# Sample-tile split-precision projections with high and low halves stacked in one stationary operand, for the input and output matmuls

A Trainium2 kernel in raw Bass, reviewed for correctness before it was run.

## The reference

~~~python
import jax, jax.numpy as jnp
from jax import lax
import numpy as np
D_MODEL = 1024
BATCH = 1
SEQ = 512
DEPTH = 2
DEC_BATCH = 8
DEC_SEQ = 8
PAST_LEN = 2048
PAGE_SIZE = 128
D_MIX = D_MODEL
RET_HEADS = 4
RET_DK = D_MIX // 2 // RET_HEADS
RET_DV = RET_DK
RET_WIDTH = RET_HEADS * RET_DV
RET_CHUNK = 128
MLA_HEADS = 4
MLA_NOPE = 128
MLA_ROPE = 64
MLA_DV = (D_MIX - RET_WIDTH) // MLA_HEADS
MLA_WIDTH = MLA_HEADS * MLA_DV
Q_RANK = 384
KV_RANK = 256
MLA_SCALE = (MLA_NOPE + MLA_ROPE) ** -0.5
ATTN_BLOCK = 128
ROPE_BASE = 10000.0
EPS = 1e-6
GN_EPS = 1e-5
NEG_INF = -1e30
IN_COLS = 2 * RET_HEADS * RET_DK + 2 * RET_WIDTH + Q_RANK + KV_RANK + MLA_ROPE + MLA_WIDTH
kernel_name = "hymba_retention_mla_decode_step"
def _split_points():
    sizes = (RET_HEADS * RET_DK, RET_HEADS * RET_DK, RET_WIDTH, RET_WIDTH,
             Q_RANK, KV_RANK, MLA_ROPE, MLA_WIDTH)
    return tuple(int(v) for v in np.cumsum(sizes)[:-1])
def rmsnorm(x, w):
    xf = x.astype(jnp.float32)
    y = xf * lax.rsqrt(jnp.mean(xf * xf, axis=-1, keepdims=True) + EPS)
    return (y * w.astype(jnp.float32)).astype(x.dtype)
def rope_cos_sin(pos, dim):
    inv = ROPE_BASE ** (-(jnp.arange(0, dim, 2, dtype=jnp.float32) / dim))
    ang = pos.astype(jnp.float32)[:, None] * inv[None, :]
    return jnp.cos(ang), jnp.sin(ang)
def apply_rope(x, cos, sin):
    xf = x.astype(jnp.float32)
    half = xf.shape[-1] // 2
    x1, x2 = xf[..., :half], xf[..., half:]
    return jnp.concatenate([x1 * cos - x2 * sin, x2 * cos + x1 * sin], axis=-1).astype(x.dtype)
def head_groupnorm(o, w):
    mu = jnp.mean(o, axis=-1, keepdims=True)
    d = o - mu
    var = jnp.mean(d * d, axis=-1, keepdims=True)
    return d * lax.rsqrt(var + GN_EPS) * w.astype(jnp.float32).reshape(RET_HEADS, RET_DV)
def retention_scan(q, k, v, s0, chunk):
    b, t, h, _ = q.shape
    dv = v.shape[-1]
    n = t // chunk
    log_g = jnp.log1p(-jnp.exp2(-5.0 - jnp.arange(h, dtype=jnp.float32)))
    i = jnp.arange(chunk, dtype=jnp.float32)
    diff = i[:, None] - i[None, :]
    intra = jnp.where(diff >= 0, jnp.exp(log_g[:, None, None] * jnp.maximum(diff, 0.0)), 0.0)
    q_dec = jnp.exp(log_g[None, :] * (i[:, None] + 1.0))
    k_dec = jnp.exp(log_g[None, :] * (chunk - 1.0 - i[:, None]))
    s_dec = jnp.exp(log_g * chunk)
    def to_chunks(a):
        return a.reshape(b, n, chunk, h, a.shape[-1]).transpose(1, 0, 2, 3, 4)
    def step(s, xs):
        qc, kc, vc = xs
        a = jnp.einsum('bihd,bjhd->bhij', qc, kc) * intra
        o = jnp.einsum('bhij,bjhe->bihe', a, vc)
        o = o + jnp.einsum('bihd,bhde->bihe', qc, s) * q_dec[None, :, :, None]
        s = s * s_dec[None, :, None, None] + jnp.einsum(
            'bjhd,bjhe->bhde', kc * k_dec[None, :, :, None], vc)
        return s, o
    s, o = lax.scan(step, s0, (to_chunks(q), to_chunks(k), to_chunks(v)))
    o = o.transpose(1, 0, 2, 3, 4).reshape(b, t, h, dv)
    return o, s
def mla_keys_values(c, p):
    lead = c.shape[:-1]
    kn = rmsnorm((c @ p['w_kb']).reshape(*lead, MLA_HEADS, MLA_NOPE), p['kn_w'])
    v = (c @ p['w_vb']).reshape(*lead, MLA_HEADS, MLA_DV)
    return kn, v
def mla_softmax(qn, qp, kn, kp, v, mask):
    s = jnp.einsum('bqhd,bkhd->bhqk', qn, kn) + jnp.einsum('bqhd,bkd->bhqk', qp, kp)
    s = jnp.where(mask, s.astype(jnp.float32) * MLA_SCALE, NEG_INF)
    pr = jax.nn.softmax(s, axis=-1).astype(v.dtype)
    return jnp.einsum('bhqk,bkhd->bqhd', pr, v)
def mla_attend_prompt(qn, qp, c, kpe, p):
    b, t = c.shape[:2]
    kn, v = mla_keys_values(c, p)
    nb = t // ATTN_BLOCK
    def blocks(a):
        return a.reshape(b, nb, ATTN_BLOCK, *a.shape[2:]).swapaxes(0, 1)
    k_pos = jnp.arange(t)
    def one(xs):
        qn_b, qp_b, blk = xs
        q_pos = blk * ATTN_BLOCK + jnp.arange(ATTN_BLOCK)
        mask = k_pos[None, :] <= q_pos[:, None]
        return mla_softmax(qn_b, qp_b, kn, kpe, v, mask)
    o = lax.map(one, (blocks(qn), blocks(qp), jnp.arange(nb)))
    return o.swapaxes(0, 1).reshape(b, t, MLA_HEADS, MLA_DV)
def mla_attend_sample(qn, qp, c, kpe, p, cache_ckv, cache_kpe, page_table, layer):
    past = page_table.shape[1] * PAGE_SIZE
    t = c.shape[1]
    def one(xs):
        pt, qn_s, qp_s, c_s, kpe_s = xs
        c_all = jnp.concatenate([cache_ckv[layer, pt].reshape(-1, KV_RANK).astype(c_s.dtype), c_s], axis=0)
        kp_all = jnp.concatenate([cache_kpe[layer, pt].reshape(-1, MLA_ROPE).astype(kpe_s.dtype), kpe_s], axis=0)
        kn, v = mla_keys_values(c_all[None], p)
        q_pos = past + jnp.arange(t)
        mask = jnp.arange(c_all.shape[0])[None, :] <= q_pos[:, None]
        return mla_softmax(qn_s[None], qp_s[None], kn, kp_all[None], v, mask)[0]
    return lax.map(one, (page_table, qn, qp, c, kpe))
def layer_forward(x, pos, p, ret_s0, ret_chunk, attend):
    b, t, _ = x.shape
    h = rmsnorm(x, p['norm_w'])
    z = h @ p['w_in']
    q_r, k_r, v_r, g_r, q_lat, c_raw, kpe_raw, g_a = jnp.split(z, _split_points(), axis=-1)
    cos_r, sin_r = rope_cos_sin(pos, RET_DK)
    q_r = apply_rope(q_r.reshape(b, t, RET_HEADS, RET_DK).astype(jnp.float32), cos_r[:, None, :], sin_r[:, None, :])
    k_r = apply_rope(k_r.reshape(b, t, RET_HEADS, RET_DK).astype(jnp.float32), cos_r[:, None, :], sin_r[:, None, :]) * (RET_DK ** -0.5)
    v_r = v_r.reshape(b, t, RET_HEADS, RET_DV).astype(jnp.float32)
    o_r, s_new = retention_scan(q_r, k_r, v_r, ret_s0.astype(jnp.float32), ret_chunk)
    o_r = head_groupnorm(o_r, p['ret_gn_w']).reshape(b, t, RET_WIDTH).astype(x.dtype) * jax.nn.silu(g_r)
    q = (rmsnorm(q_lat, p['q_a_norm_w']) @ p['w_qb']).reshape(b, t, MLA_HEADS, MLA_NOPE + MLA_ROPE)
    cos_a, sin_a = rope_cos_sin(pos, MLA_ROPE)
    qn = rmsnorm(q[..., :MLA_NOPE], p['qn_w'])
    qp = apply_rope(rmsnorm(q[..., MLA_NOPE:], p['qp_w']), cos_a[:, None, :], sin_a[:, None, :])
    c = rmsnorm(c_raw, p['kv_a_norm_w'])
    kpe = apply_rope(rmsnorm(kpe_raw, p['kp_w']), cos_a, sin_a)
    o_a = attend(qn, qp, c, kpe, p).reshape(b, t, MLA_WIDTH) * jax.nn.silu(g_a)
    y = jnp.concatenate([o_r, o_a], axis=-1) @ p['w_out']
    return x + y, c, kpe, s_new.astype(x.dtype)
def setup_inputs(seed: int = 0) -> dict:
    key = jax.random.key(seed)
    ks = jax.random.split(key, 24)
    f32 = jnp.float32
    n_pages = PAST_LEN // PAGE_SIZE
    n_used = DEC_BATCH * n_pages
    n_pool = n_used + n_used // 4
    def nrm(k, shape, scale):
        return jax.random.normal(k, shape, f32) * scale
    def gain(k, n):
        return 1.0 + 0.02 * jax.random.normal(k, (DEPTH, n), f32)
    page_table = jax.random.permutation(ks[0], n_pool)[:n_used].reshape(DEC_BATCH, n_pages).astype(jnp.int32)
    return {
        "x_prompt": nrm(ks[1], (BATCH, SEQ, D_MODEL), 1.0),
        "x_sample": nrm(ks[2], (DEC_BATCH, DEC_SEQ, D_MODEL), 1.0),
        "cache_ckv": nrm(ks[3], (DEPTH, n_pool, PAGE_SIZE, KV_RANK), 1.0),
        "cache_kpe": nrm(ks[4], (DEPTH, n_pool, PAGE_SIZE, MLA_ROPE), 1.0),
        "state_ret": nrm(ks[5], (DEPTH, DEC_BATCH, RET_HEADS, RET_DK, RET_DV), 0.5),
        "page_table": page_table,
        "norm_w": gain(ks[6], D_MODEL),
        "w_in": nrm(ks[7], (DEPTH, D_MODEL, IN_COLS), D_MODEL ** -0.5),
        "q_a_norm_w": gain(ks[8], Q_RANK),
        "w_qb": nrm(ks[9], (DEPTH, Q_RANK, MLA_HEADS * (MLA_NOPE + MLA_ROPE)), Q_RANK ** -0.5),
        "qn_w": gain(ks[10], MLA_NOPE),
        "qp_w": gain(ks[11], MLA_ROPE),
        "kv_a_norm_w": gain(ks[12], KV_RANK),
        "kp_w": gain(ks[13], MLA_ROPE),
        "w_kb": nrm(ks[14], (DEPTH, KV_RANK, MLA_HEADS * MLA_NOPE), KV_RANK ** -0.5),
        "kn_w": gain(ks[15], MLA_NOPE),
        "w_vb": nrm(ks[16], (DEPTH, KV_RANK, MLA_HEADS * MLA_DV), KV_RANK ** -0.5),
        "ret_gn_w": gain(ks[17], RET_WIDTH),
        "w_out": nrm(ks[18], (DEPTH, D_MIX, D_MODEL), D_MIX ** -0.5),
    }
def reference(x_prompt, x_sample, cache_ckv, cache_kpe, state_ret, page_table,
              norm_w, w_in, q_a_norm_w, w_qb, qn_w, qp_w, kv_a_norm_w, kp_w,
              w_kb, kn_w, w_vb, ret_gn_w, w_out):
    b_p, t_p, _ = x_prompt.shape
    t_s = x_sample.shape[1]
    past = page_table.shape[1] * PAGE_SIZE
    pos_p = jnp.arange(t_p, dtype=jnp.int32)
    pos_s = past + jnp.arange(t_s, dtype=jnp.int32)
    ret_zero = jnp.zeros((b_p, RET_HEADS, RET_DK, RET_DV), jnp.float32)
    hp, hs = x_prompt, x_sample
    ckv_p, kpe_p, ret_p, ckv_s, kpe_s, ret_s = [], [], [], [], [], []
    for l in range(DEPTH):
        p = {"norm_w": norm_w[l], "w_in": w_in[l], "q_a_norm_w": q_a_norm_w[l], "w_qb": w_qb[l],
             "qn_w": qn_w[l], "qp_w": qp_w[l], "kv_a_norm_w": kv_a_norm_w[l], "kp_w": kp_w[l],
             "w_kb": w_kb[l], "kn_w": kn_w[l], "w_vb": w_vb[l], "ret_gn_w": ret_gn_w[l], "w_out": w_out[l]}
        hp, c1, k1, s1 = layer_forward(hp, pos_p, p, ret_zero, RET_CHUNK, mla_attend_prompt)
        attend_s = lambda qn, qp, c, kpe, pp, _l=l: mla_attend_sample(
            qn, qp, c, kpe, pp, cache_ckv, cache_kpe, page_table, _l)
        hs, c2, k2, s2 = layer_forward(hs, pos_s, p, state_ret[l], t_s, attend_s)
        ckv_p.append(c1); kpe_p.append(k1); ret_p.append(s1)
        ckv_s.append(c2); kpe_s.append(k2); ret_s.append(s2)
    return (hp, hs, jnp.stack(ckv_p), jnp.stack(kpe_p), jnp.stack(ret_p),
            jnp.stack(ckv_s), jnp.stack(kpe_s), jnp.stack(ret_s))
_drawn_inputs = setup_inputs
def setup_inputs(seed=0):
    import zlib
    import numpy as np
    out = dict(_drawn_inputs(seed))
    spreads = {}
    factors = {'cache_ckv': 2.788,
     'cache_kpe': 5.388,
     'q_a_norm_w': 8.0,
     'qn_w': 8.0,
     'qp_w': 8.0,
     'kv_a_norm_w': 2.865,
     'kp_w': 2.754,
     'kn_w': 8.0,
     'ret_gn_w': 4.887}
    for name, (base, spread) in spreads.items():
        noise = np.random.default_rng([zlib.crc32(name.encode()), seed]).standard_normal(out[name].shape)
        drawn = base * np.exp(spread * noise) if base else spread * noise
        out[name] = __import__('jax').numpy.asarray(drawn.astype(out[name].dtype))
    for name, factor in factors.items():
        out[name] = (out[name] * factor).astype(out[name].dtype)
    return out
~~~

## The kernel before

This version passed the check below.

Parts that the change does not touch are left out, as marked.

~~~python
import numpy as np
import concourse.bass as bass
from concourse import mybir
from concourse.alu_op_type import AluOpType as ALU
FP32 = mybir.dt.float32
FP32R = mybir.dt.float32r
INT32 = mybir.dt.int32
ACT = mybir.ActivationFunctionType
AX = mybir.AxisListType
P = 128
DEPTH, D, SEQ = 2, 1024, 512
NB, NT = 8, 8
PAGE, NPAGE, POOL = 128, 16, 160
H, DK = 4, 128
ROPE, QR, KVR = 64, 384, 256
TILES = SEQ // P + 1
S_TILE = TILES - 1
ST = NB * NT
TOK = SEQ + ST
DC = D // P
KC = KVR // P
QC = QR // P
HW = H * DK
C_K, C_V, C_GR, C_QL = HW, 2 * HW, 3 * HW, 4 * HW
C_C = C_QL + QR
C_KPE = C_C + KVR
C_GA = C_KPE + ROPE
H0 = 2 * D
COLS = C_GA + HW
NG = 8
GW = COLS // NG
OG = (0, 344, 684, 1024)
SCALE = float((DK + ROPE) ** -0.5)
EPS, GN_EPS, NEG = 1e-6, 1e-5, -1e30
PAIRS = NPAGE // 2
HALF = NPAGE // 2
QUARTERS = 4
QPAGES = NPAGE // QUARTERS
KT = NPAGE + 1
HQ = H * NT
LOG_G = np.log1p(-np.exp2(-5.0 - np.arange(H, dtype=np.float32))).astype(np.float32)
def rows(t):
    return ST if t == S_TILE else P
def constants():
# ... lines 45 to 69 left out
    parts = [("ident", np.eye(P)), ("ones", np.ones((P, P))), ("causal", causal), ("future", future),
             ("step_mask", step_mask), ("new_mask", new_mask), ("own", own), ("cos_r", cr), ("sin_r", sr),
             ("cos_a", ca), ("sin_a", sa), ("decay", decay), ("chunk_decay", chunk_decay),
             ("neg_half", np.full((P, 1), -0.5)), ("key_mean", np.tile([[1.0 / DK, EPS]], (P, 1)))]
# ... lines 74 to 80 left out
CONST, PLACE = constants()
def build(nc, x_prompt, x_sample, cache_ckv, cache_kpe, state_ret, page_table, norm_w, w_in, q_a_norm_w,
# ... lines 83 to 103 left out
    qkn_w = place("qkn_w", [P, 1])
    wqb = place("wqb", [P, QC, H * (DK + ROPE)])
    wkb = place("wkb", [P, KC, HW])
    wq_hi = place("wq_hi", [P, KC, HQ + HW + HQ], FP32R)
    wq_lo = place("wq_lo", [P, KC, HQ + HW + HQ], FP32R)
    wvb = place("wvb", [P, KC, HW])
    pages = place("pages", [1, NB * NPAGE], INT32)
    stat = place("stat", [P, 64])
    rstat = place("rstat", [P, 64])
    pool_tmp = place("pool_tmp", [P, 64])
    A0 = base[0]
    at = [A0]
    hT_hi = place("hT_hi", [P, DC, TOK], FP32R, at)
    hT_lo = place("hT_lo", [P, DC, TOK], FP32R, at)
    raw = place("raw", [P, 4, 2, GW], FP32, at)
    W_HI1 = at[0] + 4 * DC * GW
    w_hi = place("w_hi", [P, 2, DC, GW], FP32R, at)
    w_lo = place("w_lo", [P, 2, DC, GW], FP32R, at)
    assert at[0] <= nc.sbuf_usable_end, at[0]
    at = [A0]
    qt32 = place("qt32", [P, KC, NB, H, NT], FP32, at)
    qt_hi = place("qt_hi", [P, KC, NB, H, NT], FP32R, at)
    qt_lo = place("qt_lo", [P, KC, NB, H, NT], FP32R, at)
    qp_s = place("qp_s", [P, NB, 2, H, NT], FP32, at)
    s_new = place("s_new", [P, NB, H, NT], FP32, at)
    olat = place("olat", [P, KC, H, ST], FP32, at)
    c_new = place("c_new", [P, KVR], FP32, at)
    D0 = at[0]
    V = place("V", [P, TILES - 1, HW], FP32, at)
# ... lines 133 to 138 left out
    KPE_AT = at[0]
# ... lines 140 to 155 left out
    S_AT = at[0]
    S = place("S", [P, H, DK], FP32, at)
# ... lines 158 to 168 left out
    END = nc.sbuf_usable_end // 64 * 64
    S0_AT = END - 4 * H * NB * DK
    QK_AT = S0_AT - 2 * 4 * 2 * HW
# ... lines 172 to 175 left out
    KP_AT = S0_AT - 4 * NPAGE * ROPE
# ... lines 177 to 192 left out
    mdiag = place("mdiag", [HQ, HQ], FP32, at)
    den = place("den", [P, HQ], FP32, at)
    rden = place("rden", [HQ, 1], FP32, at)
    on_s = place("on_s", [HQ, KVR], FP32, at)
    N0 = OG[1] - OG[0]
    at[0] = max(at[0], W_HI1)
    wout0 = place("wout0", [P, 4, 2, N0], FP32, at)
    assert at[0] <= W_HI1 + 4 * DC * GW, (at[0], W_HI1)
    kpT = place("kpT", [P, 2, P], FP32, at)
    Ssc = place("Ssc", [P, 2, KT, HQ], FP32, at)
    Tn = place("Tn", [P, HALF, HQ], FP32, at)
    assert at[0] <= KP_AT, (at[0], KP_AT)
    ps = nc.alloc_psum_tensor("ps", [P, 8, 512], FP32)
    layer_sems = []
    def sem(name, per_layer=True):
        s = nc.alloc_semaphore(name)
        if per_layer:
            layer_sems.append(s)
        return s
    NBLK = H * S_TILE
    STEPS = (2, 5, 8, 11, 14, NBLK + 1)
    def mix_tile(k):
        return S_TILE if k == 0 else k - 1
    engines = ("tensor", "scalar", "vector", "gpsimd")
    arrived = {n: sem("arrived_" + n, False) for n in engines}
    go = {n: sem("go_" + n, False) for n in engines}
    const_in, pages_in = sem("const_in", False), sem("pages_in", False)
    x_in = [sem(f"x_in{t}", False) for t in range(TILES)]
    norm_in, wsmall_in, xold_in, s0_in, wout0_in = (sem(n) for n in
        ("norm_w_in", "wsmall_in", "xold_in", "s0_in", "wout0_in"))
# ... lines 223 to 246 left out
    ks_kept, qs_ps, qs_kept, vm_ok, up_ps, up_ok, up_scaled = (sem(n) for n in
        ("step_keys_kept", "step_read_in_psum", "step_read_kept", "step_v_masked", "step_update_in_psum",
         "step_state_added", "step_state_scaled"))
    sc_ps, sc_max, p_ok, pT_ps, pT_kept, po_ps, po_ok = (sem(n) for n in
        ("attn_scores_in_psum", "attn_max_ready", "attn_probs_ready", "attn_probs_turned",
         "attn_probs_kept", "attn_out_in_psum", "attn_y_ready"))
    c_turned, c_hi_ok, c_lo_ok, kp_turned, kpT_ok, kk_ps, kk_sq, kk_kept, kk_ss, kk_rs = (sem(n) for n in
        ("page_latents_turned", "page_hi_kept", "page_lo_kept", "page_kpe_turned", "page_kpe_kept",
         "page_keys_in_psum", "page_keys_squared", "page_scores_kept", "page_keys_summed", "page_inv_root"))
    qs_ok, rp_ps, rp_kept, ds_ok, m1_ok, m1_turned, m2_ok, mb_ps, sh_ok, pr_ok = (sem(n) for n in
        ("sequence_queries_beside_w", "rotary_scores_in_psum", "rotary_scores_kept", "half_scores_ready",
         "max_over_tiles", "max_turned", "max_diagonal", "max_spread", "scores_shifted", "probs_ready"))
    den_ok, den_ps, pv_ps, pv_all, on_ok, ot_ps, pv_ok = (sem(n) for n in
        ("denominators_summed", "denominators_turned", "latents_attended_a_quarter", "latents_attended", "latents_divided",
         "attended_turned", "attended_kept"))
    dy_ps, dy_ok = sem("decode_v_in_psum"), sem("decode_y_ready")
    y_ready, y_turned, y_hi, y_lo, out_ps, x_new = (sem(n) for n in
        ("y_ready", "y_turned", "y_hi_kept", "y_lo_kept", "out_in_psum", "x_new_ready"))
    late_sems = [stage, out_done, norm_in, wsmall_in, xold_in, wout0_in, w_hi_ok, w_lo_ok,
                 y_ready, y_turned, y_hi, y_lo, out_ps, x_new] + raw_in
    OUTS = 8
    X_OUTS = 6
    SMALL = 10
    def stage_end(eng, k):
        eng.drain()
        eng.sem_inc(stage, 1)
        eng.wait_ge(stage, len(engines) * (k + 1))
    def layer_end(eng, name):
        eng.drain()
        eng.sem_inc(arrived[name], 1)
        eng.wait_ge(go[name], 1)
        eng.sem_clear(go[name])
# ... lines 279 to 283 left out
    def _(sp):
# ... lines 285 to 287 left out
        w_out_t = w_out.rearrange("l (c p) n -> l p c n", p=P)
        def spread(dst, src, l, n, done):
            row = src[l:l + 1, :] if isinstance(l, int) else src[bass.ds(l, 1), :]
            sp.dma_start(dst, row.to_broadcast((P, n))).then_inc(done, 16)
        def load_norm(l):
            spread(norm_b[:, :], norm_w, l, D, norm_in)
        def load_w_in(l):
            for k in range(4):
                sp.dma_start(raw[:, k, :, :], w_in_t[l][:, 2 * k:2 * k + 2, 0:GW]).then_inc(raw_in[k], 16)
        def load_small(l):
            spread(gn_b[:, :], ret_gn_w, l, HW, wsmall_in)
# ... lines 299 to 305 left out
            for dst, w in ((wqb, w_qb), (wkb, w_kb), (wvb, w_vb)):
                sp.dma_start(dst[:, :, :], w.rearrange("l (c p) n -> l p c n", p=P)[l]).then_inc(wsmall_in, 16)
        def load_x(t):
            src = x_sample.rearrange("b t d -> (b t) d") if t == S_TILE else x_prompt[0, t * P:(t + 1) * P, :]
# ... lines 310 to 319 left out
        for g in range(3):
            cols = slice(OG[g], OG[g + 1])
            sp.dma_start(y_prompt[0, :, cols], x_prompt[0, :, cols]).then_inc(x_out, 16)
            sp.dma_start(ys_t[:, cols], x_sample.rearrange("b t d -> (b t) d")[:, cols]).then_inc(x_out, 16)
        sp.wait_ge(pages_in, 16)
        with sp.Fori(0, DEPTH) as L:
            def layer(ap):
                return ap[L]
            with sp.Fori(1, NG) as g:
                for k in range(4):
                    sp.wait_ge(w_lo_ok, g * 4 + (k - 3))
                    sp.dma_start(raw[:, k, :, :],
                                 layer(w_in_t)[:, 2 * k:2 * k + 2, bass.ds(g * GW, GW)]).then_inc(raw_in[k], 16)
            sp.wait_ge(stage, 4 * 1)
            for h in range(H):
# ... lines 335 to 337 left out
            sp.dma_start(ckv_p[bass.ds(L, 1), 0, :, :].rearrange("l (t p) k -> p (l t) k", p=P),
                           z[:, 0:S_TILE, C_C:C_C + KVR]).then_inc(out_done, 16)
            sp.dma_start(kpe_p[bass.ds(L, 1), 0, :, :].rearrange("l (t p) k -> p (l t) k", p=P),
                           kpe[:, 0:S_TILE, :]).then_inc(out_done, 16)
            sp.dma_start(ckv_s[bass.ds(L, 1), :, :, :].rearrange("l b t k -> (l b t) k"),
                           zc(S_TILE, C_C, KVR)).then_inc(out_done, 16)
            sp.dma_start(kpe_s[bass.ds(L, 1), :, :, :].rearrange("l b t k -> (l b t) k"),
                           kpe[0:ST, S_TILE, :]).then_inc(out_done, 16)
            for h in range(H):
                sp.wait_ge(up_scaled, h + 1)
# ... lines 348 to 355 left out
            def load_seq(seq, b, wait, quarters=range(QUARTERS)):
                for k in quarters:
                    numbers = [load_page(seq, b, k * QPAGES + n) for n in range(QPAGES)]
                    if wait is not None:
                        sp.wait_ge(pv_ps, wait * QUARTERS + (k + 1))
                    for n, v in enumerate(numbers):
# ... lines 362 to 367 left out
            load_seq(0, 0, None, range(0, 2))
            sp.wait_ge(s_ok, S_TILE)
            sp.dma_start(ret_p[bass.ds(L, 1), 0, :, :, :].rearrange("l h k e -> k (l h) e"),
                         S[:, :, :]).then_inc(state_out, 16)
            load_seq(0, 0, None, range(2, QUARTERS))
            sp.wait_ge(stage, 4 * 3)
            load_seq(1, 1, None)
            sp.wait_ge(x_out, 16 * X_OUTS)
            sp.sem_clear(x_out)
            sp.dma_start(z[:, 0:S_TILE, 0:D], yp_t).then_inc(xold_in, 16)
            sp.dma_start(z[0:ST, S_TILE, 0:D], ys_t).then_inc(xold_in, 16)
            sp.wait_ge(state_out, 16)
            for k in range(4):
# ... lines 381 to 385 left out
            for g in range(1, 3):
                for k in range(4):
                    if g == 2:
                        sp.wait_ge(w_lo_ok, 4 * (NG + g - 1) + k + 1)
                    n = OG[g + 1] - OG[g]
                    sp.dma_start(raw[:, k, :, 0:n], layer(w_out_t)[:, 2 * k:2 * k + 2, OG[g]:OG[g + 1]])\
                        .then_inc(raw_in[k], 16)
            nxt = sp.snap(1 - L)
            load_norm(nxt)
# ... lines 395 to 398 left out
            for k in range(4):
                sp.wait_ge(w_lo_ok, 4 * (NG + 2) + k + 1)
            load_w_in(nxt)
            for g in range(3):
                cols = slice(OG[g], OG[g + 1])
                sp.wait_ge(x_new, (g + 1) * TILES)
                sp.dma_start(yp_t[:, :, cols], z[:, 0:S_TILE, cols]).then_inc(x_out, 16)
                sp.dma_start(ys_t[:, cols], z[0:ST, S_TILE, cols]).then_inc(x_out, 16)
            sp.wait_ge(out_done, 16 * OUTS)
            sp.wait_ge(norm_in, 16 * 2)
            sp.wait_ge(wsmall_in, 16 * 2 * SMALL)
            for k in range(4):
                sp.wait_ge(raw_in[k], 16 * (NG + 3))
            for n in engines:
                sp.wait_ge(arrived[n], 1)
# ... lines 414 to 419 left out
            for k in range(4):
                sp.sem_inc(raw_in[k], 16)
            for n in engines:
                sp.sem_inc(go[n], 1)
        sp.wait_ge(x_out, 16 * X_OUTS)
    @block.tensor
    def _(pe):
        def product(out, lhs, rhs, first, last):
            (a_hi, a_lo), (b_hi, b_lo) = lhs, rhs
            pe.matmul(out, a_hi, b_hi, start=first, stop=False)
            pe.matmul(out, a_hi, b_lo, start=False, stop=False)
            return pe.matmul(out, a_lo, b_hi, start=False, stop=last)
        def turn_tile(t, src, n_src, done, lo):
            n = rows(t)
            pe.wait_ge(n_src, t + 1)
            for half in range(2):
                u = 2 * t + half
                if u >= 3:
                    pe.wait_ge(lo, u - 2)
                for c in range(4):
                    m = pe.transpose(ps[:, 5 + u % 3, c * P:c * P + n], src(t, 4 * half + c), ident[0:n, 0:n])
                m.then_inc(done, 1)
        def first_group(turn, tile_product):
            turn(0)
            for t in range(TILES):
                if t + 1 < TILES:
                    turn(t + 1)
                tile_product(t)
        pe.wait_ge(const_in, 16)
        with pe.Fori(0, DEPTH) as L:
            def tile_product(g, par, t, first):
                n = rows(t)
                if first:
                    pe.wait_ge(x_lo, 2 * (t + 1))
                else:
                    pe.wait_ge(z_kept, g * TILES + (t - TILES + 1))
                for c in range(DC):
                    m = product(ps[0:n, t, 0:GW],
                                (hT_hi[:, c, t * P:t * P + n], hT_lo[:, c, t * P:t * P + n]),
                                (w_hi[:, par, c, :], w_lo[:, par, c, :]), c == 0, c == DC - 1)
                m.then_inc(z_in_psum, 1)
            def group(g, par, first):
                pe.wait_ge(w_lo_ok, g * 4 + 4)
                for t in range(TILES):
                    tile_product(g, par, t, first)
            def first_product(t):
                if t == 0:
                    pe.wait_ge(w_lo_ok, 4)
                tile_product(0, 0, t, True)
            first_group(lambda t: turn_tile(t, lambda t, c: zc(t, H0 + c * P, P), x_normed, x_turned, x_lo),
                        first_product)
            group(1, 1, False)
            with pe.Fori(1, NG // 2) as i:
                group(i * 2, 0, False)
                group(i * 2 + 1, 1, False)
# ... lines 475 to 678 left out
            CUT = (HQ + HW) // 2
# ... lines 680 to 717 left out
            O_MT, O_MB, O_PV, O_DEN, O_T = 0, P, P + HQ, P + HQ + KVR, P + HQ + KVR + 1
# ... lines 719 to 768 left out
            with pe.Fori(1, NB // 2) as i:
                sequence(i * 2 - 1, 1, i, i + 1, False, False)
                sequence(i * 2, 0, i + 1, i + 1, False, False)
            sequence(NB - 1, 1, NB // 2, None, False, True)
            tail_max_turn(NB - 1)
            tail_max_spread(NB - 1)
            tail_attend(NB - 1, 1)
            tail_den(NB - 1)
            tail_turn(NB - 1)
            pe.wait_ge(pv_ok, NB)
            for h in range(H):
                for c in range(KC):
                    m = pe.matmul(ps[0:ST, 0, h * DK:(h + 1) * DK], olat[:, c, h, :], wvb[:, c, h * DK:(h + 1) * DK],
                                  start=c == 0, stop=c == KC - 1)
            m.then_inc(dy_ps, 1)
            stage_end(pe, 3)
            def out_product(g, t):
                n, n_cols = rows(t), OG[g + 1] - OG[g]
                if t == 0:
                    pe.wait_ge(w_lo_ok, 4 * NG + 4 * (g + 1))
                if g:
                    pe.wait_ge(x_new, TILES * (g - 1) + t + 1)
                else:
                    pe.wait_ge(y_lo, 2 * (t + 1))
                for c in range(DC):
                    m = product(ps[0:n, t, 0:n_cols],
                                (hT_hi[:, c, t * P:t * P + n], hT_lo[:, c, t * P:t * P + n]),
                                (w_hi[:, g % 2, c, 0:n_cols], w_lo[:, g % 2, c, 0:n_cols]), c == 0, c == DC - 1)
                m.then_inc(out_ps, 1)
            first_group(lambda t: turn_tile(t, lambda t, c: zc(t, (C_GR if c < 4 else C_GA) + (c % 4) * P, P),
                                            y_ready, y_turned, y_lo),
                        lambda t: out_product(0, t))
            for g in range(1, 3):
                for t in range(TILES):
                    out_product(g, t)
            layer_end(pe, "tensor")
    @block.scalar
    def _(act):
        def keep_hi(t, turned, kept, scale):
            n = rows(t)
            for half in range(2):
                u = 2 * t + half
                act.wait_ge(turned, u + 1)
                act.activation(hT_hi[:, 4 * half:4 * half + 4, t * P:t * P + n],
                               ps[:, 5 + u % 3, :].rearrange("p (c n) -> p c n", c=4)[:, :, 0:n],
                               ACT.Copy, scale=scale).then_inc(kept, 1)
        act.wait_ge(const_in, 16)
        act.wait_ge(cleared, 1)
        with act.Fori(0, DEPTH) as L:
            def square_x(t):
                act.wait_ge(x_in[t], 16)
                act.activation(zc(t, D, D), zc(t, 0, D), ACT.Square, accum_out=stat[0:rows(t), t:t + 1])
                act.drain()
                act.sem_inc(x_sq, 1)
            def split(g, par, first):
                for k in range(4):
                    if k == 0 and not first:
                        act.wait_ge(z_in_psum, (g - 1) * TILES)
                    act.wait_ge(raw_in[k], 16 * (g + 1))
                    act.activation(w_hi[:, par, 2 * k:2 * k + 2, :], raw[:, k, :, :], ACT.Copy).then_inc(w_hi_ok, 1)
            square_x(0)
            split(0, 0, True)
            square_x(1)
            square_x(2)
            for t in range(TILES):
                keep_hi(t, x_turned, x_hi, 1.0)
                if t + 3 < TILES:
                    square_x(t + 3)
            split(1, 1, True)
            with act.Fori(1, NG // 2) as i:
                split(i * 2, 0, False)
                split(i * 2 + 1, 1, False)
            for t in range(TILES):
                n = rows(t)
                act.wait_ge(z_kept, (NG - 2) * TILES + t + 1)
                for k, (c0, w) in enumerate(((C_QL, QR), (C_C, KVR), (C_KPE, ROPE))):
                    act.activation(ps[0:n, 5 + k, 0:w], zc(t, c0, w), ACT.Square,
                                   accum_out=stat[0:n, k * 8 + t:k * 8 + t + 1]).then_inc(lat_sq, 1)
                act.drain()
            stage_end(act, 0)
            act.wait_ge(wsmall_in, 16 * SMALL)
            act.wait_ge(wkbT_ps, 1)
            act.activation(wkbT[:, :, :].rearrange("p h (c k) -> p (h c k)", c=KC),
                           ps[:, 6:8, :].rearrange("p b n -> p (b n)"), ACT.Copy).then_inc(wkbT_kept, 1)
            act.activation(wq_hi[:, :, HQ:HQ + HW], wkb[:, :, :], ACT.Copy).then_inc(wkb_hi_ok, 1)
            def gates(t):
                n = rows(t)
                if t >= 2:
                    act.wait_ge(gate_ok, t - 1)
                for k, c0 in enumerate((C_GR, C_GA)):
                    m = act.activation(gate[0:n, t % 2, k * HW:(k + 1) * HW], zc(t, c0, HW), ACT.Tanh, scale=0.5)
                m.then_inc(gate_tanh, 1)
            act.wait_ge(qkn_ok, 1)
            def keep_latents(t):
# ... lines 863 to 866 left out
                act.activation(qlT[:, t % 2, :, 0:n],
                               ps[:, 0, 0:QC * P].rearrange("p (c n) -> p c n", c=QC)[:, :, 0:n],
                               ACT.Copy).then_inc(lat_kept, 1)
                act.activation(kpeT[:, t * P:t * P + n], ps[0:ROPE, 0, QC * P:QC * P + n], ACT.Copy)\
                    .then_inc(lat_kept, 1)
                act.activation(cT[:, :, t * P:t * P + n],
                               ps[:, 1, 0:KC * P].rearrange("p (c n) -> p c n", c=KC)[:, :, 0:n],
                               ACT.Copy).then_inc(lat_kept, 1)
            def post_a(t):
                n = rows(t)
# ... lines 877 to 884 left out
                if t < S_TILE:
                    act.activation(V[:, t, :], ps[:, 7, :], ACT.Copy).then_inc(v_kept, 1)
            def post_b(t):
                n = rows(t)
                act.wait_ge(q_turned, t + 1)
                act.activation(qnT[:, :, t * P:t * P + n],
                               ps[:, 4, :].rearrange("p (h n) -> p h n", h=H)[:, :, 0:n],
                               ACT.Copy, scale=qkn_w[:, 0:1]).then_inc(q_kept, 1)
                act.activation(qpT[:, :, t * P:t * P + n],
                               ps[0:ROPE, 5, :].rearrange("p (h n) -> p h n", h=H)[:, :, 0:n],
# ... lines 895 to 901 left out
                else:
# ... lines 903 to 905 left out
                    act.activation(knT[:, :, t * P:(t + 1) * P],
                                   ps[:, 4, :].rearrange("p (h n) -> p h n", h=H), ACT.Copy).then_inc(k_kept, 1)
            keep_latents(0)
            for t in range(TILES + 1):
# ... lines 910 to 918 left out
            for c in range(KC):
                act.activation(qt32[:, c, :, :, :].rearrange("p b h q -> p h b q"),
                               ps[:, 0, c * H * ST:(c + 1) * H * ST].rearrange("p (h b q) -> p h b q", h=H, b=NB),
                               ACT.Copy).then_inc(absorb_kept, 1)
            act.drain()
            act.activation(qt_hi[:, :, :, :, :].rearrange("p c b h q -> p (c b h q)"),
# ... lines 925 to 927 left out
            def ret_keep(k):
# ... lines 929 to 932 left out
                act.activation(qkT[:, :, 0:n], ps[:, 0:2, :].rearrange("p b (h n) -> p (b h) n", h=H)[:, :, 0:n],
                               ACT.Copy).then_inc(r_kept, 1)
            def step_scale(h):
                act.wait_ge(up_ok, h + 1)
                act.activation(S0[:, h, :, :], S0[:, h, :, :], ACT.Copy, scale=float(np.exp(NT * np.float64(LOG_G[h]))))\
                    .then_inc(up_scaled, 1)
            def attn_step(n):
# ... lines 940 to 945 left out
                act.activation(pr[:, 0:(i + 1) * P], ps[:, 4 + n % 2, 0:(i + 1) * P], ACT.Exp,
                               bias=mx[:, n, 1:2], scale=SCALE, accum_out=mx[:, n, 2:3]).then_inc(p_ok, 1)
                act.wait_ge(pT_ps, n + 1)
                if n >= 1:
                    act.wait_ge(po_ps, n)
                act.activation(prT[:, 0:(i + 1) * P], ps[:, 6, 0:(i + 1) * P], ACT.Copy).then_inc(pT_kept, 1)
            for n in range(STEPS[0]):
                attn_step(n)
            ret_keep(0)
            act.wait_ge(roped, 1)
            act.activation(ks[0:ST, :, :], qk[0:ST, 0, H:2 * H, :], ACT.Copy).then_inc(ks_kept, 1)
            act.wait_ge(qs_ps, 1)
            act.activation(oT[:, :, :].rearrange("p h n -> p (h n)"), ps[:, 0, 0:H * ST], ACT.Copy).then_inc(qs_kept, 1)
            for k in range(TILES):
                n0 = STEPS[k]
# ... lines 961 to 970 left out
            def keep_pair(n, q, first):
# ... lines 972 to 977 left out
                act.wait_ge(kp_turned, n + 1)
                act.activation(kpT[:, par, :], ps[:, 5, 0:P], ACT.Copy).then_inc(kpT_ok, 1)
            def square_pair(n, seq, b, q, first):
                CUT = (HQ + HW) // 2
                if not first:
                    act.wait_ge(kk_ss, n - 1)
                for j in range(2):
# ... lines 985 to 987 left out
                    src = ps[:, 1 + 2 * j, 0:HQ] if b == 0 else ps[:, 2 + 2 * j, CUT - HQ:CUT]
                    act.activation(nope[:, b, 2 * q + j, :], src, ACT.Copy).then_inc(kk_kept, 1)
                act.wait_ge(rp_ps, n + 1)
                act.activation(rot[:, b, 2 * q:2 * q + 2, :].rearrange("p n c -> p (n c)"), ps[:, 6, 0:2 * HQ],
                               ACT.Copy).then_inc(rp_kept, 1)
            def tail_exp(s, b):
                act.wait_ge(sh_ok, s + 1)
                act.activation(Pr[:, b, :, :], Ssc[:, b, :, :], ACT.Exp, scale=SCALE).then_inc(pr_ok, 1)
            def sequence(seq, b, first, last):
                for q in range(PAIRS):
# ... lines 998 to 1013 left out
            def split_out(g):
# ... lines 1015 to 1017 left out
                for k in range(4):
                    if k == 0 and g == 1:
                        act.wait_ge(w_lo_ok, 4 * (NG + 1))
                    if k == 0 and g == 2:
                        act.wait_ge(out_ps, TILES)
                    if g:
                        act.wait_ge(raw_in[k], 16 * (NG + g))
                    act.activation(w_hi[:, g % 2, 2 * k:2 * k + 2, 0:n],
                                   raw[:, k, :, 0:n] if g else wout0[:, k, :, :], ACT.Copy).then_inc(w_hi_ok, 1)
            split_out(0)
            for t in range(TILES):
                keep_hi(t, y_turned, y_hi, 0.5)
            split_out(1)
            split_out(2)
            layer_end(act, "scalar")
    @block.vector
    def _(dve):
        def keep_lo(t, turned, hi, kept, scale):
            n = rows(t)
            for half in range(2):
                u = 2 * t + half
                dve.wait_ge(turned, u + 1)
                dve.wait_ge(hi, u + 1)
                dst = (slice(None), slice(4 * half, 4 * half + 4), slice(t * P, t * P + n))
                dve.scalar_tensor_tensor(
                    out=hT_lo[dst], in0=ps[:, 5 + u % 3, :].rearrange("p (c n) -> p c n", c=4)[:, :, 0:n],
                    scalar=scale, in1=hT_hi[dst].bitcast(FP32), op0=ALU.mult, op1=ALU.subtract).then_inc(kept, 1)
        dve.memset(z[ST:P, S_TILE, :], 0.0)
        dve.memset(stat[:, :], 0.0)
        dve.drain()
        dve.sem_inc(cleared, 2)
        dve.wait_ge(const_in, 16)
        with dve.Fori(0, DEPTH) as L:
            dve.wait_ge(norm_in, 16)
            def norm(t):
                n = rows(t)
                dve.wait_ge(x_rs, t + 1)
                dve.scalar_tensor_tensor(out=zc(t, H0, D), in0=zc(t, 0, D), scalar=rstat[0:n, t:t + 1],
                                         in1=norm_b[0:n, :], op0=ALU.mult, op1=ALU.mult).then_inc(x_normed, 1)
            def split(g, par):
                for k in range(4):
                    dve.wait_ge(w_hi_ok, 4 * g + k + 1)
                    dve.tensor_tensor(w_lo[:, par, 2 * k:2 * k + 2, :], raw[:, k, :, :],
                                      w_hi[:, par, 2 * k:2 * k + 2, :].bitcast(FP32), ALU.subtract)\
                        .then_inc(w_lo_ok, 1)
            def keep_z(g):
                for t in range(TILES):
                    n = rows(t)
                    dve.wait_ge(z_in_psum, TILES * g + t + 1)
                    dst = z[0:n, t, g * GW:(g + 1) * GW] if isinstance(g, int) else z[0:n, t, bass.ds(g * GW, GW)]
                    dve.tensor_scalar(dst, ps[0:n, t, 0:GW], 1.0, None, ALU.mult).then_inc(z_kept, 1)
            norm(0)
            split(0, 0)
            norm(1)
            for t in range(TILES):
                if t + 2 < TILES:
                    norm(t + 2)
                keep_lo(t, x_turned, x_hi, x_lo, 1.0)
            split(1, 1)
            dve.wait_ge(x_out, 16 * X_OUTS)
            keep_z(0)
            with dve.Fori(1, NG // 2) as i:
                split(i * 2, 0)
                keep_z(i * 2 - 1)
# ... lines 1082 to 1107 left out
            def post_q(t):
# ... lines 1109 to 1115 left out
                dve.wait_ge(k_sq, t + 1)
                dve.tensor_reduce(stat[0:n, 32:36], sq[0:n, 1, 0:4, 0:DK], AX.X, ALU.add).then_inc(k_ss, 1)
                dve.wait_ge(q_rs, t + 1)
                if t >= 1:
# ... lines 1120 to 1182 left out
            def rope_qk(k):
# ... lines 1184 to 1197 left out
                dve.tensor_tensor(q[:, :, 0, :], t1[0:n, :, 0, :], t2[0:n, :, 1, :], ALU.subtract)
                dve.tensor_tensor(q[:, :, 1, :], t1[0:n, :, 1, :], t2[0:n, :, 0, :], ALU.add).then_inc(rope_mix, 1)
            def ret_mask(k):
                n = rows(mix_tile(k))
# ... lines 1202 to 1238 left out
            def step_add(h):
                dve.wait_ge(up_ps, h + 1)
                dve.tensor_tensor(S0[:, h, :, :].rearrange("p b e -> p (b e)"),
                                  ps[:, 0:2, :].rearrange("p b n -> p (b n)"),
                                  S0[:, h, :, :].rearrange("p b e -> p (b e)"), ALU.add).then_inc(up_ok, 1)
            def attn_max(n):
                i = n // H
# ... lines 1246 to 1250 left out
                dve.drain()
                dve.tensor_scalar(mx[:, n, 1:2], mx[:, n, 0:1], -SCALE, None, ALU.mult).then_inc(sc_max, 1)
            def attn_out(n):
                i, h = divmod(n, H)
# ... lines 1255 to 1286 left out
            def keep_pair(n, q, first):
                par = q % 2
                dve.wait_ge(c_hi_ok, n + 1)
                dve.tensor_tensor(cT_lo[:, par, :, :].rearrange("p a n -> p (a n)"), ps[:, 0, :],
                                  cT_hi[:, par, :, :].rearrange("p a n -> p (a n)").bitcast(FP32),
                                  ALU.subtract).then_inc(c_lo_ok, 1)
            def beside_w(seq, b):
                c0 = b * (HQ + HW)
# ... lines 1295 to 1299 left out
            def sum_pair(n, b, q):
# ... lines 1301 to 1303 left out
                dve.tensor_reduce(kss[:, hs, 2 * k:2 * k + 2, :],
                                  ksq[:, q % 2, :, c0:c0 + HW].rearrange("p j (h k) -> p j h k", h=H),
                                  AX.X, ALU.add).then_inc(kk_ss, 1)
            def half_scores(s, b, hs):
                dve.wait_ge(rp_kept, s * PAIRS + (hs + 1) * (PAIRS // 2))
# ... lines 1309 to 1314 left out
                dve.drain()
                dve.tensor_tensor(Ssc[:, b, half, :], rot[:, b, half, :], Tn[:, :, :], ALU.add).then_inc(ds_ok, 1)
                dve.drain()
            def tail_max(s, b):
# ... lines 1319 to 1323 left out
            def tail_diag(s):
                dve.wait_ge(m1_turned, s + 1)
                dve.tensor_reduce(m2[:, :], ps[0:HQ, 7, 0:P], AX.X, ALU.max)
                dve.drain()
                dve.tensor_scalar(mdiag[:, :], ident[0:HQ, 0:HQ], m2[:, 0:1], None, ALU.mult).then_inc(m2_ok, 1)
            def tail_shift(s, b):
                dve.wait_ge(mb_ps, s + 1)
                dve.tensor_tensor(Ssc[:, b, :, :], Ssc[:, b, :, :],
                                  ps[:, 7, P:P + HQ].rearrange("p (o c) -> p o c", o=1)
                                  .to_broadcast((P, KT, HQ)), ALU.subtract).then_inc(sh_ok, 1)
            def tail_den(s, b):
                dve.wait_ge(pr_ok, s + 1)
# ... lines 1336 to 1393 left out
            def split_out(g):
                n = OG[g + 1] - OG[g]
                for k in range(4):
                    dve.wait_ge(w_hi_ok, 4 * (NG + g) + k + 1)
                    dve.tensor_tensor(w_lo[:, g % 2, 2 * k:2 * k + 2, 0:n],
                                      raw[:, k, :, 0:n] if g else wout0[:, k, :, :],
                                      w_hi[:, g % 2, 2 * k:2 * k + 2, 0:n].bitcast(FP32), ALU.subtract)\
                        .then_inc(w_lo_ok, 1)
            split_out(0)
            for t in range(TILES):
                keep_lo(t, y_turned, y_hi, y_lo, 0.5)
            split_out(1)
            dve.wait_ge(xold_in, 32)
            for g in range(3):
                if g == 1:
                    split_out(2)
                n_cols = OG[g + 1] - OG[g]
                for t in range(TILES):
                    n = rows(t)
                    dve.wait_ge(out_ps, TILES * g + t + 1)
                    x = zc(t, OG[g], n_cols)
                    dve.tensor_tensor(x, ps[0:n, t, 0:n_cols], x, ALU.add).then_inc(x_new, 1)
            layer_end(dve, "vector")
    @block.gpsimd
    def _(pool):
        def inv_root(dst, src, tmp, n, mean, eps, done, rows_=P):
            pool.tensor_scalar(tmp, src, mean, eps, ALU.mult, ALU.add)
            pool.drain()
            nh = neg_half[0:rows_, 0:1]
            shape = dst.shape
            if len(shape) == 3:
                nh = nh.rearrange("p (a b) -> p a b", a=1)
            m = pool.tensor_tensor(dst, tmp, nh.to_broadcast(tuple(shape)), ALU.pow)
            if done is not None:
                m.then_inc(done, 1)
        pool.wait_ge(const_in, 16)
# ... lines 1430 to 1526 left out
_INS = ["x_prompt", "x_sample", "cache_ckv", "cache_kpe", "state_ret", "page_table", "norm_w", "w_in", "q_a_norm_w",
        "w_qb", "qn_w", "qp_w", "kv_a_norm_w", "kp_w", "w_kb", "kn_w", "w_vb", "ret_gn_w", "w_out"]
_OUTS = [(1, SEQ, D), (NB, NT, D), (DEPTH, 1, SEQ, KVR), (DEPTH, 1, SEQ, ROPE), (DEPTH, 1, H, DK, DK),
         (DEPTH, NB, NT, KVR), (DEPTH, NB, NT, ROPE), (DEPTH, NB, H, DK, DK)]
def kernel(**inputs):
# ... lines 1532 to 1535 left out
    for name in _INS + ["constants"]:
        a = np.ascontiguousarray(CONST if name == "constants" else inputs[name])
        arrays[f"in_{name}"] = a
        args.append(nc.dram_tensor(f"in_{name}", a.shape, mybir.dt.from_np(a.dtype), kind="ExternalInput").ap())
    for i, shape in enumerate(_OUTS):
        args.append(nc.dram_tensor(f"out_{i}", shape, FP32, kind="ExternalOutput").ap())
# ... lines 1542 to 1545 left out
~~~

## The change

The sample tile has only 64 tokens, so its split-precision products used half of the array's columns and took three matmuls per contraction chunk. The change puts the high and low halves of the transposed sample activations side by side in `hT_s`, so two matmuls per chunk give the high part on PSUM partitions 0-63 and the low part on 64-127. ScalarE moves the low part down to partitions 0-63 in SBUF, and VectorE adds the two when it evacuates the bank. The prompt tiles keep their three-matmul product.

~~~diff
--- before.py
+++ after.py
@@ -112,10 +112,11 @@
     rstat = place("rstat", [P, 64])
     pool_tmp = place("pool_tmp", [P, 64])
     A0 = base[0]
     at = [A0]
-    hT_hi = place("hT_hi", [P, DC, TOK], FP32R, at)
-    hT_lo = place("hT_lo", [P, DC, TOK], FP32R, at)
+    hT_hi = place("hT_hi", [P, DC, SEQ], FP32R, at)
+    hT_lo = place("hT_lo", [P, DC, SEQ], FP32R, at)
+    hT_s = place("hT_s", [P, DC, 2 * ST], FP32R, at)
     raw = place("raw", [P, 4, 2, GW], FP32, at)
     W_HI1 = at[0] + 4 * DC * GW
     w_hi = place("w_hi", [P, 2, DC, GW], FP32R, at)
     w_lo = place("w_lo", [P, 2, DC, GW], FP32R, at)
@@ -201,8 +202,9 @@
     kpT = place("kpT", [P, 2, P], FP32, at)
     Ssc = place("Ssc", [P, 2, KT, HQ], FP32, at)
     Tn = place("Tn", [P, HALF, HQ], FP32, at)
     assert at[0] <= KP_AT, (at[0], KP_AT)
+    out_s = z[0:ST, S_TILE, C_V:C_V + OG[1] - OG[0]]
     ps = nc.alloc_psum_tensor("ps", [P, 8, 512], FP32)
     layer_sems = []
     def sem(name, per_layer=True):
         s = nc.alloc_semaphore(name)
@@ -259,12 +261,13 @@
     den_ok, den_ps, pv_ps, pv_all, on_ok, ot_ps, pv_ok = (sem(n) for n in
         ("denominators_summed", "denominators_turned", "latents_attended_a_quarter", "latents_attended", "latents_divided",
          "attended_turned", "attended_kept"))
     dy_ps, dy_ok = sem("decode_v_in_psum"), sem("decode_y_ready")
+    z_s_moved, out_s_moved = sem("z_sample_lo_moved"), sem("out_sample_lo_moved")
     y_ready, y_turned, y_hi, y_lo, out_ps, x_new = (sem(n) for n in
         ("y_ready", "y_turned", "y_hi_kept", "y_lo_kept", "out_in_psum", "x_new_ready"))
     late_sems = [stage, out_done, norm_in, wsmall_in, xold_in, wout0_in, w_hi_ok, w_lo_ok,
-                 y_ready, y_turned, y_hi, y_lo, out_ps, x_new] + raw_in
+                 y_ready, y_turned, y_hi, y_lo, out_ps, x_new, out_s_moved] + raw_in
     OUTS = 8
     X_OUTS = 6
     SMALL = 10
     def stage_end(eng, k):
@@ -428,8 +431,17 @@
             (a_hi, a_lo), (b_hi, b_lo) = lhs, rhs
             pe.matmul(out, a_hi, b_hi, start=first, stop=False)
             pe.matmul(out, a_hi, b_lo, start=False, stop=False)
             return pe.matmul(out, a_lo, b_hi, start=False, stop=last)
+        def tile_products(out, t, w_h, w_l):
+            for c in range(DC):
+                if t == S_TILE:
+                    pe.matmul(out, hT_s[:, c, :], w_h(c), start=c == 0, stop=False)
+                    m = pe.matmul(out, hT_s[:, c, :], w_l(c), start=False, stop=c == DC - 1)
+                else:
+                    rows_t = slice(t * P, (t + 1) * P)
+                    m = product(out, (hT_hi[:, c, rows_t], hT_lo[:, c, rows_t]), (w_h(c), w_l(c)), c == 0, c == DC - 1)
+            return m
         def turn_tile(t, src, n_src, done, lo):
             n = rows(t)
             pe.wait_ge(n_src, t + 1)
             for half in range(2):
@@ -447,18 +459,14 @@
                 tile_product(t)
         pe.wait_ge(const_in, 16)
         with pe.Fori(0, DEPTH) as L:
             def tile_product(g, par, t, first):
-                n = rows(t)
                 if first:
                     pe.wait_ge(x_lo, 2 * (t + 1))
                 else:
                     pe.wait_ge(z_kept, g * TILES + (t - TILES + 1))
-                for c in range(DC):
-                    m = product(ps[0:n, t, 0:GW],
-                                (hT_hi[:, c, t * P:t * P + n], hT_lo[:, c, t * P:t * P + n]),
-                                (w_hi[:, par, c, :], w_lo[:, par, c, :]), c == 0, c == DC - 1)
-                m.then_inc(z_in_psum, 1)
+                tile_products(ps[:, t, 0:GW], t, lambda c: w_hi[:, par, c, :], lambda c: w_lo[:, par, c, :])\
+                    .then_inc(z_in_psum, 1)
             def group(g, par, first):
                 pe.wait_ge(w_lo_ok, g * 4 + 4)
                 for t in range(TILES):
                     tile_product(g, par, t, first)
@@ -782,20 +790,17 @@
                                   start=c == 0, stop=c == KC - 1)
             m.then_inc(dy_ps, 1)
             stage_end(pe, 3)
             def out_product(g, t):
-                n, n_cols = rows(t), OG[g + 1] - OG[g]
+                n_cols = OG[g + 1] - OG[g]
                 if t == 0:
                     pe.wait_ge(w_lo_ok, 4 * NG + 4 * (g + 1))
                 if g:
                     pe.wait_ge(x_new, TILES * (g - 1) + t + 1)
                 else:
                     pe.wait_ge(y_lo, 2 * (t + 1))
-                for c in range(DC):
-                    m = product(ps[0:n, t, 0:n_cols],
-                                (hT_hi[:, c, t * P:t * P + n], hT_lo[:, c, t * P:t * P + n]),
-                                (w_hi[:, g % 2, c, 0:n_cols], w_lo[:, g % 2, c, 0:n_cols]), c == 0, c == DC - 1)
-                m.then_inc(out_ps, 1)
+                tile_products(ps[:, t, 0:n_cols], t, lambda c: w_hi[:, g % 2, c, 0:n_cols],
+                              lambda c: w_lo[:, g % 2, c, 0:n_cols]).then_inc(out_ps, 1)
             first_group(lambda t: turn_tile(t, lambda t, c: zc(t, (C_GR if c < 4 else C_GA) + (c % 4) * P, P),
                                             y_ready, y_turned, y_lo),
                         lambda t: out_product(0, t))
             for g in range(1, 3):
@@ -808,9 +813,10 @@
             n = rows(t)
             for half in range(2):
                 u = 2 * t + half
                 act.wait_ge(turned, u + 1)
-                act.activation(hT_hi[:, 4 * half:4 * half + 4, t * P:t * P + n],
+                cs = slice(4 * half, 4 * half + 4)
+                act.activation(hT_s[:, cs, 0:ST] if t == S_TILE else hT_hi[:, cs, t * P:t * P + n],
                                ps[:, 5 + u % 3, :].rearrange("p (c n) -> p c n", c=4)[:, :, 0:n],
                                ACT.Copy, scale=scale).then_inc(kept, 1)
         act.wait_ge(const_in, 16)
         act.wait_ge(cleared, 1)
@@ -825,8 +831,12 @@
                     if k == 0 and not first:
                         act.wait_ge(z_in_psum, (g - 1) * TILES)
                     act.wait_ge(raw_in[k], 16 * (g + 1))
                     act.activation(w_hi[:, par, 2 * k:2 * k + 2, :], raw[:, k, :, :], ACT.Copy).then_inc(w_hi_ok, 1)
+            def move_z(g):
+                act.wait_ge(z_in_psum, TILES * g + TILES)
+                dst = z[0:ST, S_TILE, g * GW:(g + 1) * GW] if isinstance(g, int) else z[0:ST, S_TILE, bass.ds(g * GW, GW)]
+                act.activation(dst, ps[ST:P, S_TILE, 0:GW], ACT.Copy).then_inc(z_s_moved, 1)
             square_x(0)
             split(0, 0, True)
             square_x(1)
             square_x(2)
@@ -834,18 +844,23 @@
                 keep_hi(t, x_turned, x_hi, 1.0)
                 if t + 3 < TILES:
                     square_x(t + 3)
             split(1, 1, True)
+            act.wait_ge(x_out, 16 * X_OUTS)
             with act.Fori(1, NG // 2) as i:
+                move_z(i * 2 - 2)
                 split(i * 2, 0, False)
+                move_z(i * 2 - 1)
                 split(i * 2 + 1, 1, False)
+            move_z(NG - 2)
             for t in range(TILES):
                 n = rows(t)
                 act.wait_ge(z_kept, (NG - 2) * TILES + t + 1)
                 for k, (c0, w) in enumerate(((C_QL, QR), (C_C, KVR), (C_KPE, ROPE))):
                     act.activation(ps[0:n, 5 + k, 0:w], zc(t, c0, w), ACT.Square,
                                    accum_out=stat[0:n, k * 8 + t:k * 8 + t + 1]).then_inc(lat_sq, 1)
                 act.drain()
+            move_z(NG - 1)
             stage_end(act, 0)
             act.wait_ge(wsmall_in, 16 * SMALL)
             act.wait_ge(wkbT_ps, 1)
             act.activation(wkbT[:, :, :].rearrange("p h (c k) -> p (h c k)", c=KC),
@@ -1027,9 +1042,17 @@
             split_out(0)
             for t in range(TILES):
                 keep_hi(t, y_turned, y_hi, 0.5)
             split_out(1)
+            def move_out(g):
+                act.wait_ge(out_ps, TILES * g + TILES)
+                if g:
+                    act.wait_ge(x_new, TILES * g)
+                n_cols = OG[g + 1] - OG[g]
+                act.activation(out_s[:, 0:n_cols], ps[ST:P, S_TILE, 0:n_cols], ACT.Copy).then_inc(out_s_moved, 1)
             split_out(2)
+            for g in range(3):
+                move_out(g)
             layer_end(act, "scalar")
     @block.vector
     def _(dve):
         def keep_lo(t, turned, hi, kept, scale):
@@ -1037,12 +1060,14 @@
             for half in range(2):
                 u = 2 * t + half
                 dve.wait_ge(turned, u + 1)
                 dve.wait_ge(hi, u + 1)
-                dst = (slice(None), slice(4 * half, 4 * half + 4), slice(t * P, t * P + n))
+                cs = slice(4 * half, 4 * half + 4)
+                hi_t = hT_s[:, cs, 0:ST] if t == S_TILE else hT_hi[:, cs, t * P:t * P + n]
+                lo_t = hT_s[:, cs, ST:2 * ST] if t == S_TILE else hT_lo[:, cs, t * P:t * P + n]
                 dve.scalar_tensor_tensor(
-                    out=hT_lo[dst], in0=ps[:, 5 + u % 3, :].rearrange("p (c n) -> p c n", c=4)[:, :, 0:n],
-                    scalar=scale, in1=hT_hi[dst].bitcast(FP32), op0=ALU.mult, op1=ALU.subtract).then_inc(kept, 1)
+                    out=lo_t, in0=ps[:, 5 + u % 3, :].rearrange("p (c n) -> p c n", c=4)[:, :, 0:n],
+                    scalar=scale, in1=hi_t.bitcast(FP32), op0=ALU.mult, op1=ALU.subtract).then_inc(kept, 1)
         dve.memset(z[ST:P, S_TILE, :], 0.0)
         dve.memset(stat[:, :], 0.0)
         dve.drain()
         dve.sem_inc(cleared, 2)
@@ -1064,9 +1089,13 @@
                 for t in range(TILES):
                     n = rows(t)
                     dve.wait_ge(z_in_psum, TILES * g + t + 1)
                     dst = z[0:n, t, g * GW:(g + 1) * GW] if isinstance(g, int) else z[0:n, t, bass.ds(g * GW, GW)]
-                    dve.tensor_scalar(dst, ps[0:n, t, 0:GW], 1.0, None, ALU.mult).then_inc(z_kept, 1)
+                    if t == S_TILE:
+                        dve.wait_ge(z_s_moved, g + 1)
+                        dve.tensor_tensor(dst, ps[0:n, t, 0:GW], dst, ALU.add).then_inc(z_kept, 1)
+                    else:
+                        dve.tensor_scalar(dst, ps[0:n, t, 0:GW], 1.0, None, ALU.mult).then_inc(z_kept, 1)
             norm(0)
             split(0, 0)
             norm(1)
             for t in range(TILES):
@@ -1411,8 +1440,12 @@
                 for t in range(TILES):
                     n = rows(t)
                     dve.wait_ge(out_ps, TILES * g + t + 1)
                     x = zc(t, OG[g], n_cols)
+                    if t == S_TILE:
+                        dve.wait_ge(out_s_moved, g + 1)
+                        dve.tensor_tensor(x, out_s[:, 0:n_cols], x, ALU.add)
+                        dve.drain()
                     dve.tensor_tensor(x, ps[0:n, t, 0:n_cols], x, ALU.add).then_inc(x_new, 1)
             layer_end(dve, "vector")
     @block.gpsimd
     def _(pool):
~~~

## The check

The check is the build for the chip, then a run in the instruction-level simulator with its race detector on. The run must end, and the outputs must be finite and agree with the reference within bounds. The ways it can end:

A. it passes
B. a data race: two accesses to the same memory (SBUF, PSUM or DRAM) that nothing orders, a PSUM bank conflict among them
C. a semaphore race: a wait that different increments can meet, or an increment or clear that is not ordered with a wait and can change what the wait sees
D. deadlock or hang: instructions wait on each other for ever, whether the build finds the cycle, the simulator stops, or the run times out
E. NaN or inf turns up in an output or on the way
F. wrong values: finite, but they differ from the reference by more than the check allows
G. a read of memory that was never written or still holds another tile's data, or an access out of bounds
H. the build refuses the kernel: no space, an operand or instruction that the hardware rules do not allow, or a check of the builder such as low-precision accumulation
I. the chip stops the program with an error

## The review, before the run

**Layout.** The old `hT_hi` and `hT_lo` took 2·8·576·4 = 36864 bytes per partition. The new buffers take 2·8·512·4 + 8·128·4 = 36864. So `raw`, `W_HI1`, `w_hi` and every alias keep their addresses. Prompt slices end at column 512, inside the new shape.

**`hT_s`.** ScalarE writes columns 0:64 and VectorE writes 64:128 after `dve.wait_ge(hi, u + 1)`. TensorE waits for `x_lo` or `y_lo` at 2(t+1) = 10, so all 128 columns of all eight chunks are written. Both writers output FP32R.

**Matmul and numerics.** Start is set only on the `w_h` matmul of c = 0, and stop on the `w_l` matmul of c = 7. Partitions 0-63 get hi·Wh + hi·Wl and 64-127 get lo·Wh + lo·Wl. Their sum is the old result plus the small lo·lo term, so precision does not suffer.

**PSUM bank 4.** TensorE writes it, then ScalarE reads partitions 64-127 after `z_in_psum` reaches 5g+5. VectorE reads 0-63 only after `z_s_moved` reaches g+1. TensorE's next write waits for `z_kept` at 5g+5, which VectorE raises after both reads. In the output phase `out_ps`, `out_s_moved` and `x_new` form the same chain. Transposes stay in banks 5-7.

**`z` overwritten by ScalarE.** `move_z(0)` writes columns 0:408, which hold x. The layer-end stores still read x in layer 2, and `act.wait_ge(x_out, 16 * X_OUTS)` covers them with six DMAs × 16 = 96. SP clears `x_out` only after `sp.wait_ge(stage, 4 * 3)`, long after ScalarE's wait. The norm reads and the transposes of columns 2048:3072 precede `z_in_psum` = 5 through `x_normed` and TensorE's program order.

**Input-phase deadlock.** `move_z(2i-2)` waits for 10i-5, exactly what `split(2i)` already waited for. `move_z(2i-1)` waits for 10i, the same as `split(2i+1)`. The loop covers groups 0-5 and the tail covers 6 and 7, so eight increments meet waits up to 8. `move_z(6)` precedes the latent squares, which need `z_kept` = 35. `move_z(7)` follows them and needs only TensorE's group 7, whose requirements do not include it. Group 7 writes columns 2856:3264, past the latent columns that end at 2752.

**Output-phase deadlock.** VectorE's g = 0 add on tile 4 waits for `move_out(0)`, which ScalarE reaches after `split_out(2)`. That split needs `out_ps` = 5 and the third weight load. The load needs `w_lo_ok` from VectorE's `split_out(1)`, issued before the adds. VectorE's own `split_out(2)` comes at g = 1. There is no cycle. `move_out(1)` and `move_out(2)` wait for `x_new` at 5 and 10, so `out_s` is not overwritten before it is read.

**`out_s`, the least trusted place.** It borrows sample columns 1024:1368 of `z`, the retention V columns, and some of their users are elided. `move_out(0)` waits for `out_ps` = 5, which follows `y_ready` of the sample tile, so any read feeding y is finished. The state update belongs to the retention stage, behind the stage barriers. The x loads and stores use only columns 0:1024. The next layer's `square_x` writes there after `layer_end`.

**Same-engine hazard.** The two VectorE adds into `x` have `dve.drain()` between them. `keep_z` uses one add with one PSUM input.

**Semaphore clears.** `out_s_moved` is in `late_sems`, as it must be. `z_s_moved` has its last wait before stage 0 ends, so an earlier clear is safe. Two more semaphores should fit easily.

**Operand legality.** The ScalarE copy reads from partition 64 and writes from partition 0. Both are quadrant starts over 64 partitions. Both SBUF inputs of the `out_s` add start at partition 0. The register-held column offset in `dst` follows the form VectorE already used. For i = 1..3, `i * 2 - 2` is never negative.

Chances: A 0.88, B 0.04, C 0.01, D 0.02, E 0.01, F 0.02, G 0.01, H 0.01, I 0.00.

Forecast: A.

## The result

The version passed the check. It also gave the right result on a Trainium2 chip.

## Which parts matter

Each of these was run through the same check:

- the change without its part at lines 1041 to 1415 (from `dst = (slice(None), slice(4 * half, 4 * half + 4), slice(t * P, t * P `) of the kernel before: was refused by the build ("IndexError: slice (Some(512), Some(576), None) for dimension 2 is out of range [0, 512] for [128, 8, 512] /   line 1565, in kernel: build(nc, *args) /   line 1056, in build: @block.vector")

## Why

The check passed, and the version gave the right result on a chip. The reasons below come from reading the code, because the only run with a part left out stopped at the build.

**Arithmetic.** TensorE writes all 128 partitions of bank 4. Partitions 0-63 get hi·Wh + hi·Wl, and partitions 64-127 get lo·Wh + lo·Wl. Start is set only on the first of the sixteen matmuls (`start=c == 0`) and stop only on the last. The sum is the old three-term product plus lo·lo. If the second matmul of a chunk also had start at c = 0, on the chip hi·Wh and lo·Wh of that chunk would be lost (not run).

**Adding the halves.** The Trainium skill's PSUM page says that a VectorE instruction given two PSUM tensors reads the second as zeros, without an error. The code avoids that: ScalarE first copies `ps[ST:P, S_TILE, ...]` to SBUF, and each VectorE add has one PSUM input or none. By that rule, one direct VectorE add of the two PSUM halves would, on the chip, lose whichever half is its second input (not run).

**`z` as landing place.** `move_z(0)` overwrites columns that the x stores of the previous trip may still be reading. `act.wait_ge(x_out, 16 * X_OUTS)` requires 96, which is six DMAs of 16. VectorE's own `x_out` wait would not protect this write, because ScalarE now writes those columns first. The ScalarE wait orders the copy behind the stores.

**Input-phase waits.** In trip i, `move_z(i * 2 - 2)` waits for `z_in_psum` = 10i−5, the value that the following `split(i * 2, 0, False)` already required. `move_z(i * 2 - 1)` waits for 10i. Six copies in the loop and two after it make eight increments, against waits `g + 1` up to 8. Had `move_z(i * 2)` stood before `split(i * 2, ...)`, ScalarE would wait for a group whose weights its own later split provides: a deadlock (not run).

**Output-phase order.** ScalarE issues `split_out(2)` and then the three `move_out` calls. `split_out(2)` needs `out_ps` = 5 and the third weight load. That load follows VectorE's `split_out(1)`, which comes before VectorE's adds. `move_out(2)` placed before `split_out(2)` would wait for products whose weights are not yet split (not run).

**`out_s` reuse.** `dve.wait_ge(out_s_moved, g + 1)` orders each read after its copy. The next overwrite waits for `x_new` = 5g. TensorE's group g already waits for that value at tile 4, so `out_ps` implies it. `dve.drain()` separates the two adds into `x`.

**The run with a part left out.** Without the VectorE edits, the build refused a slice 512:576 of an axis of 512. This shows that VectorE's sample-tile slice no longer fits the shrunk buffers. It stopped at `keep_lo`, so it says nothing of the `keep_z` or output adds.

**Not settled.** Some users of the V columns under `out_s`, and the clearing of `z_s_moved`, are in lines left out. The passing run supports them but does not show the ordering line.

## On a chip

The check counts a PSUM bank conflict as a data race, but a simulator pass alone does not prove that the chip raises no PSUM collision and shows no stale same-engine data, both of which the skill pages describe on silicon. The run on a Trainium2 chip gave the right result, so neither spoiled that run. Nothing shown says how many chip runs were made.

## The review in hindsight

The forecast was right. The deciding step was to count each ScalarE wait against what ScalarE already waited for: `move_z(2i-2)` needs 10i−5, the same as `split(2i)`, so in the loop the copies make ScalarE wait for nothing that the split after them did not already wait for. VectorE's new waits on `z_s_moved` are a separate edge, which needs its own check. The same care in the output phase followed the third weight load back to VectorE's `split_out(1)`.

The review also checked that ScalarE's own `x_out` wait covers the x stores, and that SP's clear comes long after it.

It named `out_s` as the least trusted place and closed it partly by inference, since "The state update belongs to the retention stage, behind the stage barriers" rests on lines left out. It said that some of the users are elided.

One small gap is real: the review noted that `keep_z` has one PSUM input but did not say why that matters. On the chip, a single VectorE add with two PSUM inputs would read zeros for the second, and the ScalarE copies avoid that form.

## What to carry to other kernels

When two parts of a result are stacked on different PSUM partitions, check how they are joined: a VectorE instruction may take one PSUM tensor input, and on the chip a second is read as zeros without an error. When a new engine becomes the first to write a buffer, check that this engine itself, or a chain that ends at it, waits for the buffer's old readers. When a buffer is shrunk, search every engine for slices of the old extent; in the run with the VectorE edits left out, the build refused such a slice.
